# A change to a kernel

A Trainium2 kernel in raw Bass. Each change is traced through the code before it is run; then its result is given, and at the end why.

## The inputs

From the reference program:

~~~python
D_MODEL = 1024
BATCH = 1
SEQ = 256
DEPTH = 1
DEC_BATCH = 8
DEC_SEQ = 1
PAST_LEN = 1024
PAGE_SIZE = 128
H_A = 8
DH_A = 64
Q_BLOCK = 128
FORGET_BIAS = 7.0
H_B = 4
DK_B = 64
DV_B = 128
GLA_RANK = 16
GLA_TAU = 16.0
GLA_CHUNK = 64
N_EXPERTS = 32
TOP_K = 4
D_FF = 1024
SWIGLU_LIMIT = 7.0
SWIGLU_ALPHA = 1.702
MOE_BLOCK = 128
RMS_EPS = 1e-6
W_A = H_A * DH_A
WK_B = H_B * DK_B
WV_B = H_B * DV_B
IN_SIZES = (W_A, W_A, W_A, H_A, WK_B, WK_B, WV_B, WV_B, GLA_RANK, D_MODEL, D_MODEL)
D_IN = sum(IN_SIZES)
kernel_name = "fox_gla_parallel_moe_adaln_step"
_drawn_inputs = setup_inputs
def setup_inputs(seed: int = 0) -> dict:
    key = jax.random.key(seed)
    ks = jax.random.split(key, 40)
    n_pages = PAST_LEN // PAGE_SIZE
    n_phys = (DEC_BATCH * n_pages * 5) // 4
    f32 = jnp.float32
    def nrm(k, shape, scale):
        return jax.random.normal(k, shape, f32) * scale
    L = DEPTH
    d = D_MODEL
    inputs = {
        "x_prompt": nrm(ks[0], (BATCH, SEQ, d), 1.0),
        "x_sample": nrm(ks[1], (DEC_BATCH, DEC_SEQ, d), 1.0),
        "c_prompt": nrm(ks[2], (BATCH, d), 1.0),
        "c_sample": nrm(ks[3], (DEC_BATCH, d), 1.0),
        "cache_k": nrm(ks[4], (L, n_phys, PAGE_SIZE, H_A, DH_A), 1.0),
        "cache_v": nrm(ks[5], (L, n_phys, PAGE_SIZE, H_A, DH_A), 1.0),
        "cache_logf": jax.nn.log_sigmoid(FORGET_BIAS + nrm(ks[6], (L, n_phys, PAGE_SIZE, H_A), 1.0)),
        "state_gla": nrm(ks[7], (L, DEC_BATCH, H_B, DK_B, DV_B), 0.5),
        "page_table": jax.random.permutation(ks[8], n_phys)[:DEC_BATCH * n_pages]
                          .reshape(DEC_BATCH, n_pages).astype(jnp.int32),
        "g_mix": 1.0 + nrm(ks[9], (L, d), 0.01),
        "g_ffn": 1.0 + nrm(ks[10], (L, d), 0.01),
        "g_final": 1.0 + nrm(ks[11], (d,), 0.01),
        "w_ada": nrm(ks[12], (L, d, 6 * d), 0.5 * d ** -0.5),
        "b_ada": nrm(ks[13], (L, 6 * d), 0.01),
        "w_in": nrm(ks[14], (L, d, D_IN), d ** -0.5),
        "b_f": FORGET_BIAS + nrm(ks[15], (L, H_A), 0.5),
        "w_alpha": nrm(ks[16], (L, GLA_RANK, WK_B), GLA_RANK ** -0.5),
        "b_alpha": nrm(ks[17], (L, WK_B), 0.5),
        "g_gla": 1.0 + nrm(ks[18], (L, WV_B), 0.01),
        "w_branch": nrm(ks[19], (L, W_A + WV_B, d), W_A ** -0.5),
        "w_o": nrm(ks[20], (L, d, d), d ** -0.5),
        "w_router": nrm(ks[21], (L, d, N_EXPERTS), d ** -0.5),
        "b_router": nrm(ks[22], (L, N_EXPERTS), 0.01),
        "w_gu": nrm(ks[23], (L, N_EXPERTS, d, 2 * D_FF), d ** -0.5),
        "b_gu": nrm(ks[24], (L, N_EXPERTS, 2 * D_FF), 0.01),
        "w_d": nrm(ks[25], (L, N_EXPERTS, D_FF, d), D_FF ** -0.5),
        "b_d": nrm(ks[26], (L, N_EXPERTS, d), 0.01),
    }
    return inputs
def setup_inputs(seed=0):
    import zlib
    import numpy as np
    out = dict(_drawn_inputs(seed))
    spreads = {}
    factors = {'cache_k': 6.706,
     'cache_v': 5.467,
     'cache_logf': 200.0,
     'g_mix': 3.969,
     'g_ffn': 13.88,
     'g_final': 187.055,
     'g_gla': 30.05,
     'b_router': 24.821,
     'b_gu': 100.561,
     'b_d': 200.0}
    for name, (base, spread) in spreads.items():
        noise = np.random.default_rng([zlib.crc32(name.encode()), seed]).standard_normal(out[name].shape)
        drawn = base * np.exp(spread * noise) if base else spread * noise
        out[name] = __import__('jax').numpy.asarray(drawn.astype(out[name].dtype))
    for name, factor in factors.items():
        out[name] = (out[name] * factor).astype(out[name].dtype)
    return out
~~~

## The kernel

This version passes the check below. Parts that the changes do not touch are left out, as marked.

~~~python
from contextlib import ExitStack
import concourse.bass as bass
import numpy as np
from concourse import mybir
F32 = mybir.dt.float32
I32 = mybir.dt.int32
U32 = mybir.dt.uint32
ALU = mybir.AluOpType
ACT = mybir.ActivationFunctionType
AX_X = mybir.AxisListType.X
P = 128
D = 1024
# ... lines 13 to 18 left out
HB, DK, DV = 4, 64, 128
CH = 64
NCH = TP // CH
PAGES, PAGE, N_PHYS = 8, 128, 80
NE, TOPK, FF = 32, 4, 1024
# ... lines 24 to 28 left out
EPS = 1e-6
LIMIT, ALPHA = 7.0, 1.702
SCALE = DH ** -0.5
TAU = 16.0
NEG = -1e30
EXP_CLAMP = 80.0
QA, KA, VA, FA = 0, 512, 1024, 1536
QB, KB, VB = 1544, 1800, 2056
RB, ALR, GA, GB = 2568, 3080, 3096, 4120
TOK_TILES = [(0, 128), (128, 128), (256, 8)]
RING = ("ada0:0 ada1:1 ada2:2 ada3:3 qa:4 ka:5 K0:0 va:1 K1:2 fqk:3 K2:4 K3:0 vb:5 K4:2 rb:1 K5:4 K6:3 ga0:0 K7:5 "
        "ga1:2 ada4:4 ada5:1 ada6:3 V0:0 V1:5 V2:4 V3:1 state:3 gb0:0 V4:5 V5:4 V6:1 V7:2 ada7:5 gb1:4 ada8:1 ada9:2 "
        "ada10:3 ada11:5 wb0:0 wb1:1 wo0:2 wo1:3")
ITEMS = [pair.split(":")[0] for pair in RING.split()]
SLOT_OF = {pair.split(":")[0]: int(pair.split(":")[1]) for pair in RING.split()}
WIN = {"qa": (QA, 512), "ka": (KA, 512), "va": (VA, 512), "fqk": (QB, 512), "vb": (VB, 512),
       "rb": (RB, 512), "ga0": (GA, 512), "ga1": (GA + 512, 512), "gb0": (GB, 512), "gb1": (GB + 512, 512)}
SLOTS = 6
SLOT = 512 * KT
# ... lines 48 to 53 stand in the diff
N_SMALL = 800
def decoder_step(nc, x_prompt, x_sample, c_prompt, c_sample, cache_k, cache_v, cache_logf, state_gla,
                 page_table, g_mix, g_ffn, g_final, w_ada, b_ada, w_in, b_f, w_alpha, b_alpha, g_gla,
                 w_branch, w_o, w_router, b_router, w_gu, b_gu, w_d, b_d,
                 y_prompt, y_sample, k_prompt, v_prompt, logf_prompt, gla_prompt,
                 k_sample, v_sample, logf_sample, gla_sample):
    with ExitStack() as ctx:
        def sb(name, shape, dt=F32):
            return ctx.enter_context(nc.sbuf_tensor(name, shape, dt))
        def sem(name):
            return ctx.enter_context(nc.semaphore(name))
        ps = ctx.enter_context(nc.psum_tensor("ps", [P, 8, 512], F32))
        ring = sb("ring", [P, SLOTS, SLOT])
        ident = sb("ident", [P, P])
        ones = sb("ones", [P, P])
        before = sb("before", [P, P])
        after = sb("after", [P, P])
        causal = sb("causal", [P, 2 * P])
        keep_s_le_t = sb("keep_s_le_t", [P, CH])
# ... lines 73 to 83 left out
        hT = sb("hT", [P, KT, T])
        tok = sb("tok", [P, 3, D])
        zone = sb("zone", [P, 10560])
        k_tok = sb("k_tok", [P, 3, WA])
        v_tok = sb("v_tok", [P, 2, WA])
        oT = sb("oT", [P, 4, T])
# ... lines 90 to 96 left out
        rows_512 = sb("rows_512", [P, 512])
        def part(base, rows, off, *dims):
            n = int(np.prod(dims))
            ap = base[rows, off:off + n]
            if len(dims) == 2:
                return ap.rearrange("p (a b) -> p a b", b=dims[1])
            if len(dims) == 3:
                return ap.rearrange("p (a b c) -> p a b c", b=dims[1], c=dims[2])
            return ap
        ALLP = slice(0, P)
        q_dram = nc.dram_tensor("q_dram", [NS, WA], F32).ap()
        vb_dram = nc.dram_tensor("vb_dram", [NS, HB * DV], F32).ap()
        qT = part(zone, ALLP, 0, 4, T)
        kT = part(zone, ALLP, 1056, 4, T)
        vT = part(zone, ALLP, 2112, 4, T)
        qbT = part(zone, ALLP, 3168, 2, T)
        kbT = part(zone, ALLP, 3696, 2, T)
        vbT = part(zone, ALLP, 4224, 4, T)
        rbT = part(zone, ALLP, 5280, 4, T)
        gaT = [k_tok[:, :, :].rearrange("p a b -> p (a b)")[:, m * T:(m + 1) * T] if m < 4 else part(zone, ALLP, 6336 + (m - 4) * T if m < 6 else 1056 + (m - 6) * T, T)
               for m in range(KT)]
        gbT = part(zone, ALLP, 8448, KT, T)
        past_lf = tok[:, 0, 0:512].rearrange("p (a j) -> p a j", j=PAGES)
        past_suffix = tok[:, 0, 512:1024].rearrange("p (a j) -> p a j", j=PAGES)
        vec_rows = part(zone, slice(0, N_VEC), 0, P)
        k_new_rows, v_new_rows = k_tok[0:NS, 2, :], k_tok[32:32 + NS, 2, :]
        al_x = part(zone, ALLP, 6336, 2, T)
        al_d = part(zone, ALLP, 6864, 2 * NCH, CH)
        al_b = part(zone, ALLP, 7376, 2 * NCH, CH)
        e_q = part(zone, ALLP, 7888, 2 * NCH, CH)
        e_k = part(zone, ALLP, 8400, 2 * NCH, CH)
        e_b = part(zone, ALLP, 8912, 2 * NCH, CH)
        q_rows = part(zone, slice(0, NS), 9936, WA)
        moving = part(zone, ALLP, 9424, HB, TP)
        attn_flat = attn[:, :, :].rearrange("p a b -> p (a b)")
        k_flat = k_tok[:, :, :].rearrange("p a b -> p (a b)")
        mod_rows = rows_512[:, :]
        q_first = tok[:, :, :].rearrange("p a (b c) -> p (a b) c", c=WA)
        q_last = oT[:, :, :].rearrange("p a b -> p (a b)")[:, 0:2 * WA].rearrange("p (b c) -> p b c", c=WA)
        fT = part(attn_flat, slice(0, HA), 384, T)
        f_nabs = part(attn_flat, slice(0, HA), 648, T)
        alrT = part(attn_flat, slice(32, 48), 912, T)
        masked = rows_512[:, :]
        kd_tok = tok[:, 0, 0:512].rearrange("p (i c k) -> p i c k", i=2, c=NCH)
        stack = tok[:, 1:3, :].rearrange("p a b -> p (a b)").rearrange("p (c h v) -> p c h v", c=NCH, h=HB)
        c_rows = hT[0:9, :, :].rearrange("p a b -> p (a b)")[:, 0:D]
        junk = hT[:, :, :].rearrange("p a b -> p (a b)")[:, D + 64:2 * D + 64]
        rstd_diag = attn[:, 0, :].rearrange("p (t c) -> p t c", t=3)
        al_nabs = part(zone, ALLP, 8400, 2, T)
        ob_sq = part(zone, ALLP, 2112, 4, T)
        ob_rs = ob_sq
        obT = part(zone, ALLP, 0, 4, T)
        vb_rows = rows_512[0:NS, :]
        lf_rows = gla_S[0:NS * PAGES, :, :, :].rearrange("p a b c -> p (a b c)")
        acc = part(zone, ALLP, 0, KT, T)
        xg = part(zone, ALLP, 2112, KT, 4, CAP)
        gate_hid = part(zone, ALLP, 4160, 2 * FF)
        gate_v = part(zone, ALLP, 4160, FF)
        hid = part(zone, ALLP, 5184, FF)
        b_gu_rows = part(zone, ALLP, 6208, 2 * FF)
        pick = part(zone, ALLP, 8256, 2, 4, PCAP)
        put = part(zone, ALLP, 8704, 3, 4, CAP)
        putT = part(zone, ALLP, 9472, 2, T)
        place = part(zone, ALLP, 10000, 3, NE)
        gates = part(zone, ALLP, 10096, 3, NE)
        w_r = part(attn_flat, ALLP, 0, KT, NE)
        b_d_sb = k_flat[0:NE, 0:D]
        gatesT = k_flat[0:NE, D:D + T]
        logitsT = gatesT
        sq_zone = part(zone, ALLP, 0, KT, T)
# ... lines 167 to 174 stand in the diff
            off = at[0]
            at[0] += int(np.prod(dims))
            assert at[0] <= N_SMALL, at[0]
            return part(small, slice(0, rows), off, *dims)
        ssq = tiny(P, 3)
        rstd = tiny(P, 3)
        row_max = tiny(P, 16)
        row_sum = tiny(P, 16)
        row_inv = tiny(P, 16)
        b_last = tiny(P, 2 * NCH)
        la_new = tiny(P, 2, NS)
        qb_new = tiny(P, 2, NS, 2)
        qk_new = tiny(P, HA, NS)
        s_new = tiny(P, HA, NS)
        f_diag = tiny(NS, HA, NS)
        f_new = tiny(P, HA, NS)
        dec_max = tiny(P, HA * NS)
        dec_top = tiny(P, HA * NS)
        dec_diag = tiny(HA * NS, HA * NS)
# ... lines 194 to 198 left out
        logits = part(attn_flat, ALLP, 1024, 3, NE)
        rest = part(attn_flat, ALLP, 1120, 3, NE)
        chosen = part(attn_flat, ALLP, 1216, 3, NE)
        top8 = part(attn_flat, ALLP, 1312, 3, 8)
        keys8 = part(attn_flat, ALLP, 1336, 3, 8)
        xs_gain = part(attn_flat, ALLP, 256, KT, NS)
        b_r = part(attn_flat, ALLP, 320, NE)
        wr_gain = part(attn_flat, ALLP, 648, KT, NE)
        logit_bias = part(attn_flat, ALLP, 904, 3, NE)
        sq_sum = part(zone, ALLP, 2112, T)
# ... lines 209 to 211 left out
        row_t = attn_flat[:, 384:384 + T]
        landed = [sem(f"landed{s}") for s in range(SLOTS)]
# ... lines 214 to 218 left out
        named = {}
        def sig(name):
            if name not in named:
                named[name] = sem("s_" + name)
            return named[name]
        v_index, a_index, q_index = {}, {}, {}
        freed = {}
        slot_count = [0] * SLOTS
        landing = {}
        for item in ITEMS:
            s = SLOT_OF[item]
            slot_count[s] += 16 * (PAGES // 2 if item[0] in "KV" else 1)
            landing[item] = (s, slot_count[s])
        def slot_before(item):
            n = ITEMS.index(item)
            earlier = [other for other in ITEMS[:n] if SLOT_OF[other] == SLOT_OF[item]]
            return earlier[-1] if earlier else None
        def slot_ap(item):
            return ring[:, landing[item][0], :]
# ... lines 238 to 248 stand in the diff
            i = int(item[1:])
            return (i, n) if item[0] == "K" else (4 * (i // 4) + n % 4, 2 * (i % 4) + n // 4)
        def load_pages(eng, item, half, done, slot_free):
            slot = landing[item][0]
            rows = (cache_k if item[0] == "K" else cache_v)[0].rearrange("n s h d -> n s (h d)")
            order = range(half * PAGES // 2, (half + 1) * PAGES // 2)
            at_ = [b * PAGES + j for b, j in (page_of(item, n) for n in order)]
            pages = [eng.value_load(pages_row[0:1, a:a + 1], min_val=0, max_val=N_PHYS - 1) for a in at_]
            eng.wait_ge(*slot_free)
            for j, page in zip(order, pages):
                eng.dma_start(ring[:, slot, j * WA:(j + 1) * WA],
                              rows[bass.ds(page, 1), :, :].rearrange("a s c -> (a s) c")).then_inc(done, 16)
        block = ctx.enter_context(nc.Block())
        @block.tensor
        def _(pe):
            def vector_bank(ahead=0):
                n = len(v_index) + ahead
                if n >= 3:
                    pe.wait_ge(vector_free, n - 2)
# ... lines 268 to 302 left out
            for k in range(KT):
                bank = vector_bank()
                for t, (t0, tn) in enumerate(TOK_TILES):
                    ins = transpose(bank[:, t0:t0 + tn], tok[0:tn, t, k * P:(k + 1) * P])
                vector_filled(ins, f"xT{k}")
            def modulate(first, bank, n_parts):
                for n in n_parts:
                    item = f"ada{first + n}"
                    arrived(pe, item)
                    w = slot_ap(item)[:, 0:4096].rearrange("p (k c) -> p k c", k=2)
                    for kk in range(2):
                        for q in range(4):
                            ins = pe.matmul(bank[32 * q:32 * q + 32, :], cT[:, 2 * n + kk, :],
                                            w[:, kk, q * 512:(q + 1) * 512], start=(n == 0 and kk == 0),
                                            stop=(n == 3 and kk == 1), skip_group_check=True)
                    if n < 3:
                        release(ins, item)
                    else:
                        ins.then_inc(sig(f"mod{first // 4}_full"), 1)
                        freed[item] = (sig(f"mod{first // 4}_full"), 1)
# ... lines 323 to 338 left out
            def project(item, col, width, name, last=False, free=True):
                w = slot_ap(item)[:, 0:WIN[item][1] * KT].rearrange("p (k c) -> p k c", k=KT)
                c0 = col - WIN[item][0]
                bank = scalar_bank()
                for k in range(KT):
                    if name == "q0":
                        pe.wait_ge(sig("h_even" if k % 2 == 0 else "h_odd"), k // 2 + 1)
                    ins = pe.matmul(bank[0:width, 0:T], w[:, k, c0:c0 + width], hT[:, k, :],
                                    start=(k == 0), stop=(k == KT - 1))
                scalar_filled(ins, name)
                if last and free:
                    freed[item] = (scalar_full, len(a_index))
            def tiles(item, first, name, numbers, free=True):
                for i in numbers:
                    project(item, WIN[item][0] + first + i * P, P, f"{name}{i}",
                            last=(first + (i + 1) * P == WIN[item][1]), free=free)
# ... lines 355 to 376 left out
            for k in range(KT):
                pe.matmul(bank[0:HA, 0:T], w_f[:, k, :], hT[:, k, :], start=(k == 0), stop=(k == KT - 1),
                          skip_group_check=True)
                ins = pe.matmul(bank[32:48, 0:T], w_alr[:, k, :], hT[:, k, :], start=(k == 0), stop=(k == KT - 1),
# ... lines 381 to 449 left out
            def pair_scores(i):
                banks = [vector_bank(), vector_bank(ahead=1)]
                last = [None, None]
                for t in range(2):
                    c0, n = (0, P) if t == 0 else (P, 2 * P)
                    for f in range(2):
                        half = slice(64 * f, 64 * f + 64)
                        pe.matmul(banks[f][:, c0:c0 + n], qT[half, i, t * P:(t + 1) * P], kT[half, i, 0:n],
                                  start=True, stop=False)
                    for f in range(2):
                        half, row = slice(64 * f, 64 * f + 64), 64 * f + 2 * i + f
                        last[f] = pe.matmul(banks[f][:, c0:c0 + n], ident[half, row:row + 1].to_broadcast([64, P]),
                                            neg_cum[half, 0:n], start=False, stop=True)
                for f in range(2):
                    vector_filled(last[f], f"scores{2 * i + f}")
# ... lines 465 to 487 left out
            def gate_tile():
# ... lines 489 to 491 left out
                project(item, WIN[item][0] + m * P, P, f"{item}_{m}", last=(m == 3))
# ... lines 493 to 543 left out
            for c2 in range(2):
                bank = scalar_bank()
                for c in (2 * c2, 2 * c2 + 1):
                    for h in range(HB):
                        i, other = h // 2, 64 - 64 * (h % 2)
                        c0 = (c % 2) * 256 + i * DV
                        ins = pe.matmul(bank[other:other + 64, c0:c0 + DV], vbT[:, h, c * CH:(c + 1) * CH],
# ... lines 551 to 554 left out
            for i in range(2):
                banks, last = [vector_bank(), vector_bank(ahead=1)], [None, None]
                for c in range(NCH):
                    for f in range(2):
                        half, other = slice(64 * f, 64 * f + 64), slice(64 - 64 * f, 128 - 64 * f)
                        last[f] = pe.matmul(banks[f][other, c * CH:(c + 1) * CH], e_k[half, i * NCH + c, :],
                                            e_q[half, i * NCH + c, :], start=True, stop=True)
                for f in range(2):
                    vector_filled(last[f], f"A{i}{f}")
            pe.wait_ge(sig("kd"), 1)
            banks, last = [scalar_bank(), scalar_bank(ahead=1)], [None, None]
            for i in range(2):
                for c in range(NCH):
                    for f in range(2):
                        half, other = slice(64 * f, 64 * f + 64), slice(64 - 64 * f, 128 - 64 * f)
                        c0 = (i * NCH + c) * 64
                        last[f] = pe.matmul(banks[f][other, c0:c0 + 64], al_d[half, i * NCH + c, :],
                                            ident[half, 64 * f:64 * f + 64], start=True, stop=True)
            for f in range(2):
                scalar_filled(last[f], f"kd_tok{f}")
# ... lines 575 to 577 left out
            for i in range(2):
                banks, last = [vector_bank(), vector_bank(ahead=1)], [None, None]
                for c in range(NCH):
                    for f in range(2):
                        half, other = slice(64 * f, 64 * f + 64), slice(64 - 64 * f, 128 - 64 * f)
                        last[f] = pe.matmul(banks[f][half, c * DV:(c + 1) * DV], kd_tok[other, i, c, :],
                                            stack[other, c, 2 * i + f, :], start=True, stop=True)
                for f in range(2):
                    vector_filled(last[f], f"kv{i}{f}")
            for i in range(4, NS):
                cached_values(i)
            def gla_output(h):
                other = slice(64 - 64 * (h % 2), 128 - 64 * (h % 2))
                bank = vector_bank()
                for c in range(NCH):
                    rows = other if c == 0 else ALLP
                    ins = pe.matmul(bank[:, c * CH:(c + 1) * CH], stack[rows, c, h, :],
                                    moving[rows, h, c * CH:(c + 1) * CH], start=True, stop=True)
# ... lines 596 to 630 left out
            pe.wait_ge(sig("oT"), 1)
            wb = [slot_ap(f"wb{n}")[:, 0:4096].rearrange("p (k c) -> p k c", k=4) for n in range(2)]
            for m in range(KT):
                for n, src in enumerate((oT[:, :, :], obT)):
                    if m == 0 and n == 1:
                        pe.wait_ge(sig("gla_done"), 1)
# ... lines 637 to 669 left out
            def token_squares(sq, last):
                for t, (t0, tn) in enumerate(TOK_TILES):
                    pe.matmul(ps[0:tn, 5, 96 + t:97 + t], sq[:, t0:t0 + tn], ones[:, 0:1],
                              start=False, stop=last, skip_group_check=True)
                return pe.matmul(ps[:, 5, 99:99 + NS], ones[:, :], sq[:, TP:T],
                                 start=False, stop=last, skip_group_check=True)
            for m in range(KT):
                bank = vector_bank()
                for k in range(KT):
                    ins = pe.matmul(bank[:, 0:T], wo[k // 4][:, k % 4, m * P:(m + 1) * P], hT[:, k, :],
# ... lines 680 to 689 left out
            token_squares(sq_zone[:, KT - 1, :], True).then_inc(sig("x1_sums"), 1)
# ... lines 691 to 737 left out
            def gather(q, cold):
                pe.wait_ge(sig("pick_ready"), q + 1)
                for i in range(KT // 2):
                    if i >= 2:
                        pe.wait_ge(sig("read"), q * 10 + (i - 1))
                    elif not cold:
                        pe.wait_ge(sig("read"), q * 10 + (i - 1))
                    bank = ps[:, 6 + i % 2, :]
                    for kk in range(2):
                        k = 2 * i + kk
                        for t in range(2):
                            ins = pe.matmul(bank[:, kk * 4 * PCAP:(kk + 1) * 4 * PCAP], tok[:, t, k * P:(k + 1) * P],
# ... lines 750 to 752 left out
            def gather_half(par):
                if par == 0:
                    pe.wait_ge(sig("pick_ready"), 1)
                for i in range(2):
                    if par:
                        pe.wait_ge(sig("read"), 1 + i)
                    bank = ps[:, 6 + i, :]
                    for kk in range(4):
                        k = 4 * i + kk
                        for t in range(2):
                            ins = pe.matmul(bank[:, kk * 2 * PCAP:(kk + 1) * 2 * PCAP], tok[:, t, k * P:(k + 1) * P],
                                            pick[:, t, 2 * par:2 * par + 2, :].rearrange("p e s -> p (e s)"),
                                            start=(t == 0), stop=(t == 1))
                    ins.then_inc(sig("filled"), 1)
            def expert_slot(kind, i, n, edge):
                _, slot, value = expert_load(kind, i, n, edge)
                pe.wait_ge(landed[slot], value)
                return ring[:, slot, :]
            def gate_up(q, par, edge, cold, half_by_half=False):
                n = q * 2 + par
                if not cold:
                    if par == 0:
                        pe.wait_ge(sig("rows_ready"), q + 1)
# ... lines 776 to 785 stand in the diff
                        pe.wait_ge(sig("read"), 1 + s // 2 + 2 * par)
                    elif par == 0:
                        pe.wait_ge(sig("read"), q * 10 + (s + 1))
                    for kk in range(2):
# ... lines 790 to 802 stand in the diff
                    if par == 0 or first:
                        pe.wait_ge(sig("read"), q * 10 + (3 + 2 * par + g))
                    if par == 1:
                        pe.wait_ge(sig("added"), q * KT + (7 + g))
                    for k in range(4):
                        ins = transpose(ps[:, 6 + g, k * P:(k + 1) * P], hid[:, (4 * g + k) * P:(4 * g + k + 1) * P])
                    ins.then_inc(sig("filled"), 1)
            def turn_put(q):
                pe.wait_ge(sig("put_ready"), q + 1)
                for par in range(2):
                    pe.wait_ge(sig("read"), q * 10 + (7 + par))
                    for t, (t0, tn) in enumerate(TOK_TILES):
                        ins = transpose(ps[:, 6 + par, t0:t0 + tn],
                                        put[0:tn, t, 2 * par:2 * par + 2, :].rearrange("p e s -> p (e s)"))
                    ins.then_inc(sig("filled"), 1)
            def down(q, par, edge, cold):
                n = q * 2 + par
                if not cold:
                    pe.wait_ge(sig("ye_ready"), n)
                for s in range(2):
                    pe.wait_ge(sig("read"), q * 10 + (5 + 2 * par + s))
                    w = [expert_slot("dn", 2 * s + j, n, edge)[:, 0:4096].rearrange("p (k c) -> p k c", k=4)
                         for j in range(2)]
                    for kk in range(4):
                        k = 4 * s + kk
                        for c in range(2):
                            for j in range(2):
                                ins = pe.matmul(ps[64 * j:64 * j + CAP, 4 + c, :], hidT[:, k, j * CAP:(j + 1) * CAP],
                                                w[j][:, kk, c * 512:(c + 1) * 512],
                                                start=(k == 0), stop=(k == KT - 1), skip_group_check=True)
                                if kk == 3 and c == 1:
                                    ins.then_inc(sig("slots_used"), 1)
            def combine(q, last):
                pe.wait_ge(sig("ye_ready"), q * 2 + 2)
                pe.wait_ge(sig("read"), q * 10 + 10)
                for m in range(KT):
                    if m >= 2:
                        pe.wait_ge(sig("added"), q * KT + (KT + m - 1))
                    elif not last:
                        pe.wait_ge(sig("read"), q * 10 + (15 + m))
                    for par in range(2):
                        ins = pe.matmul(ps[:, 6 + m % 2, 0:T], ye_tok[par][:, m * P:(m + 1) * P], putT[:, par, :],
                                        start=(par == 0), stop=(par == 1))
                    ins.then_inc(sig("summed"), 1)
            def quad(q, first, last, cold):
                gate_up(q, 0, first, cold)
                if first:
                    if cold:
                        gather_half(1)
                        turn_gates()
                    gate_up(q, 1, False, False, cold)
                    turn_hidden(q, 0, cold, first)
                    if cold:
                        output_bias()
                else:
                    down(q - 1, 1, False, False)
                    turn_hidden(q, 0, cold, first)
                    combine(q - 1, False)
                    gate_up(q, 1, False, False)
                down(q, 0, False, cold)
                turn_hidden(q, 1, cold, first and not cold)
                turn_put(q)
                if not last:
                    gather(q + 1, False)
            def one_round(rnd):
                q = rnd * QUADS
                cold = isinstance(rnd, int)
                if not cold:
                    pe.wait_ge(sig("added"), q * KT + KT)
                if cold:
# ... lines 873 to 875 left out
                quad(q, True, False, cold)
# ... lines 877 to 889 left out
            for g in range(2):
                pe.wait_ge(sig("yT"), 4 * g + 4)
                for t, (t0, tn) in enumerate(TOK_TILES):
                    bank = scalar_bank()
                    for k in range(4):
                        ins = transpose(bank[0:tn, k * P:(k + 1) * P], hT[:, 4 * g + k, t0:t0 + tn])
                    scalar_filled(ins, f"y_tok{t}{g}")
        @block.scalar
        def _(act):
# ... lines 899 to 915 left out
            def copy_out(dst, name, rows=P, cols=T, func=ACT.Copy, scale=1.0):
                bank = take(name)
                src = bank[0:rows, 0:cols]
# ... lines 919 to 930 left out
            for t, (t0, tn) in enumerate(TOK_TILES):
                if t:
                    act.wait_ge(sig("ssq"), t)
                nc.scalar.activation(junk[0:tn, :], tok[0:tn, t, :], ACT.Square,
# ... lines 935 to 944 left out
            for k in range(1, KT, 2):
                nc.scalar.activation(hT[:, k, 0:TP], hT[:, k, 0:TP], ACT.Identity, bias=modT[:, k, 0:1],
# ... lines 947 to 960 left out
            def token_rows(name, t):
                dst = k_tok if name == "k" else v_tok
                out = dst[:, t, :] if t < 2 else k_new_rows if name == "k" else v_new_rows
                copy_out(out, f"{name}_tok{t}", rows=TOK_TILES[t][1], cols=512)
# ... lines 965 to 1026 left out
            for off in (6336, 1056):
                late = part(zone, ALLP, off, 2 * T)
# ... lines 1029 to 1056 left out
            for n in range(4):
                t, g = n // 2, n % 2
                act.wait_ge(sig("h2_full"), n + 1)
                nc.scalar.activation(tok[:, t, g * 512:(g + 1) * 512], ps[:, H2_BANKS[n], :], ACT.Copy,
# ... lines 1061 to 1063 left out
            def take_gathered(q):
                for i in range(KT // 2):
                    act.wait_ge(sig("filled"), q * 10 + (i + 1))
                    for kk in range(2):
                        k = 2 * i + kk
                        ins = nc.scalar.activation(
                            xg[:, k, :, 0:PCAP],
                            ps[:, 6 + i % 2, kk * 4 * PCAP:(kk + 1) * 4 * PCAP].rearrange("p (e s) -> p e s", s=PCAP),
                            ACT.Identity, bias=modT[:, 24 + k, 0:1], scale=gain2[:, k, 0:1])
                    ins.then_inc(sig("read"), 1)
            def take_half(par):
                for i in range(2):
                    act.wait_ge(sig("filled"), 2 * par + i + 1)
                    for kk in range(4):
                        k = 4 * i + kk
                        ins = nc.scalar.activation(
                            xg[:, k, 2 * par:2 * par + 2, 0:PCAP],
                            ps[:, 6 + i, kk * 2 * PCAP:(kk + 1) * 2 * PCAP].rearrange("p (e s) -> p e s", s=PCAP),
# ... lines 1082 to 1095 left out
            def take_output(q, par, last):
                act.wait_ge(sig("slots_used"), down_done(q * 2 + par, last))
                for c in range(2):
                    ins = nc.scalar.activation(ye_tok[par][:, c * 512:(c + 1) * 512], ps[:, 4 + c, :], ACT.Copy)
                ins.then_inc(sig("ye_ready"), 1)
            def quad(q, first, last):
                sigmoid(q, 0)
                if not first:
# ... lines 1104 to 1109 left out
                if not last:
                    take_gathered(q + 1)
            def one_round(rnd):
                q = rnd * QUADS
                if isinstance(rnd, int):
# ... lines 1115 to 1123 left out
            act.wait_ge(sig("gla_stored"), 32)
# ... lines 1125 to 1134 left out
            for g in range(2):
                for t, (t0, tn) in enumerate(TOK_TILES):
                    copy_out(tok[0:tn, t, g * 512:(g + 1) * 512], f"y_tok{t}{g}", rows=tn, cols=512)
        @block.vector
        def _(dve):
# ... lines 1140 to 1181 left out
            for k in range(KT):
                ins = V.tensor_tensor(hT[:, k, :], xT[:, k, :], take("rstd")[:, 0:T], ALU.mult)
# ... lines 1184 to 1188 left out
            chain(V.tensor_tensor(hT[:, :, TP:T], hT[:, :, TP:T], gain1[:, :, 1:9], ALU.mult))
            chain(V.tensor_tensor(hT[:, :, TP:T], hT[:, :, TP:T], modT[:, 0:KT, 1:9], ALU.add))
            for k in range(0, KT, 2):
                V.tensor_scalar(hT[:, k, 0:TP], hT[:, k, 0:TP], gain1[:, k, 0:1], modT[:, k, 0:1], ALU.mult,
# ... lines 1193 to 1367 left out
            for s in range(10):
# ... lines 1369 to 1393 left out
                if s % 2 == 1 and s >= 3:
                    i = (s - 3) // 2
                    give(V.tensor_copy(oT[:, i, 0:TP], take(f"o{i}")[:, 0:TP]), f"o{i}")
# ... lines 1397 to 1449 left out
            for f in range(2):
                half = slice(64 * f, 64 * f + 64)
                ins = V.tensor_tensor(oT[half, :, TP:T], o_new[half, :, :], inv4[half, :, f, :], ALU.mult)
            ins.then_inc(sig("oT"), 1)
# ... lines 1454 to 1466 left out
            ins.then_inc(sig("gla_done"), 1)
            modulation(1)
            dve.wait_ge(scalar_free, a_index["gb1_3"])
            for m in range(KT):
                give(V.tensor_tensor(hT[:, m, :], take(f"y0_{m}")[:, 0:T], gaT[m], ALU.mult), f"y0_{m}")
                give(V.tensor_tensor(gbT[:, m, :], take(f"y1_{m}")[:, 0:T], gbT[:, m, :], ALU.mult), f"y1_{m}",
                     then_read=True)
                ins = V.tensor_tensor(hT[:, m, :], hT[:, m, :], gbT[:, m, :], ALU.add)
# ... lines 1475 to 1512 left out
            dve.wait_ge(sig("x1_sums"), 1)
# ... lines 1514 to 1541 left out
            chain(V.tensor_reduce(rounds_f[:, 0:1], bank[:, 3 * NE:4 * NE], AX_X, ALU.max))
            for t in range(2):
                ins = V.scalar_tensor_tensor(out=place[:, t, :], in0=bank[:, t * NE:(t + 1) * NE], scalar=1.0,
                                             in1=chosen[:, t, :], op0=ALU.add, op1=ALU.mult)
            chain(ins)
            chain(V.tensor_scalar(place[:, 0:2, :], place[:, 0:2, :], -1.0, None, ALU.add))
            def set_pick(q):
                for t in range(2):
                    ins = V.tensor_tensor(pick[:, t, :, :], slots_iota[:, :].unsqueeze(1).to_broadcast([P, 4, PCAP]),
                                          place[:, t, bass.ds(q * 4, 4)].unsqueeze(2).to_broadcast([P, 4, PCAP]),
                                          ALU.is_equal)
                ins.then_inc(sig("pick_ready"), 1)
            def set_put(q, qq):
                dve.wait_ge(sig("filled"), q * 10 + 4)
                dve.wait_ge(sig("pick_ready"), q + 1)
                for t in range(2):
                    V.tensor_tensor(put[:, t, :, 0:PCAP], pick[:, t, :, :],
                                    gates[:, t, bass.ds(qq * 4, 4)].unsqueeze(2).to_broadcast([P, 4, PCAP]), ALU.mult)
                V.tensor_tensor(put[0:NS, 2, :, PCAP:CAP], ident[0:NS, 0:NS].unsqueeze(1).to_broadcast([NS, 4, NS]),
                                gates[0:NS, 2, bass.ds(qq * 4, 4)].unsqueeze(2).to_broadcast([NS, 4, NS]), ALU.mult)\
                    .then_inc(sig("put_ready"), 1)
            def swiglu(q, par, first, after_turn=None):
                n = q * 2 + par
                dve.wait_ge(sig("slots_used"), gate_up_done(n, first))
                V.tensor_scalar(gate_v, ps[:, 0:2, :].rearrange("p a b -> p (a b)"),
                                LIMIT, None, ALU.min).then_inc(sig("gate_ready"), 1)
                if after_turn is not None:
                    dve.wait_ge(sig("filled"), after_turn)
                V.tensor_scalar(hid, ps[:, 2:4, :].rearrange("p a b -> p (a b)"),
                                LIMIT, -LIMIT, ALU.min, ALU.max).then_inc(sig("up_clipped"), 1)
                dve.wait_ge(sig("up_clipped"), n + 1)
                V.scalar_tensor_tensor(out=hid, in0=hid, scalar=1.0, in1=gate_v, op0=ALU.add, op1=ALU.mult)\
                    .then_inc(sig("up_times_gate"), 1)
                dve.wait_ge(sig("up_times_gate"), n + 1)
                dve.wait_ge(sig("sig_ready"), n + 1)
                V.tensor_tensor(hid, hid, sig_v, ALU.mult).then_inc(sig("hid_ready"), 1)
            def add_quad(q):
                for m in range(KT):
                    dve.wait_ge(sig("summed"), q * KT + (KT + m + 1))
                    V.tensor_tensor(acc[:, m, :], acc[:, m, :], ps[:, 6 + m % 2, 0:T], ALU.add)\
                        .then_inc(sig("added"), 1)
            def quad(q, qq, first, last, cold):
                swiglu(q, 0, first)
                set_put(q, qq)
                if first:
# ... lines 1587 to 1589 left out
                if not last:
                    set_pick(qq + 1)
                if cold:
                    output_bias()
                swiglu(q, 1, False, q * 10 + 6 if first else None)
                if not last:
                    set_rows(qq + 1)
            def one_round(rnd):
                q = rnd * QUADS
                cold = isinstance(rnd, int)
                if not cold:
# ... lines 1601 to 1605 left out
                if cold:
# ... lines 1607 to 1610 left out
                quad(q, 0, True, False, cold)
# ... lines 1612 to 1651 left out
            for k in range(KT):
                V.scalar_tensor_tensor(out=hT[:, k, :], in0=xT[:, k, :], scalar=vec["g_final"][:, k:k + 1],
                                       in1=row_t, op0=ALU.mult, op1=ALU.mult).then_inc(sig("yT"), 1)
        @block.sync
        def _(sp):
# ... lines 1657 to 1659 left out
            def load(item):
                earlier = slot_before(item)
                if item[0] not in "KV" and earlier is not None:
                    sp.wait_ge(*freed[earlier])
                    if earlier == "state":
                        sp.wait_ge(sig("state_stored"), 16)
                s, _ = landing[item]
                dst = ring[:, s, :]
                if item[0:3] == "ada":
                    a = int(item[3:])
                    part_no, kp = a // 4, a % 4
                    sp.dma_start(dst[:, 0:4096].rearrange("p (k c) -> p k c", k=2),
                                 w_ada[0].rearrange("(k p) c -> p k c", p=P)[
                                     :, 2 * kp:2 * kp + 2, part_no * 2048:(part_no + 1) * 2048])\
                        .then_inc(landed[s], 16)
                elif item == "qa":
                    for c, done in ((0, landed[s]), (256, sig("qa_second"))):
                        sp.dma_start(dst[:, 0:512 * KT].rearrange("p (k c) -> p k c", k=KT)[:, :, c:c + 256],
                                     w_in[0].rearrange("(k p) c -> p k c", p=P)[:, :, QA + c:QA + c + 256])\
                            .then_inc(done, 16)
                elif item in WIN:
                    c0, n_cols = WIN[item]
                    sp.dma_start(dst[:, 0:n_cols * KT].rearrange("p (k c) -> p k c", k=KT),
                                 w_in[0].rearrange("(k p) c -> p k c", p=P)[:, :, c0:c0 + n_cols])\
                        .then_inc(landed[s], 16)
                elif item[0] in "KV":
                    b = int(item[1:])
                    if not loaded_pages[0]:
                        sp.wait_ge(sig("pages"), 32)
                        loaded_pages[0] = True
                    load_pages(sp, item, 0, landed[s], freed[earlier])
                elif item == "state":
                    sp.dma_start(dst[:, 0:NS * 2 * DV].rearrange("p (a v) -> p a v", v=DV),
                                 state_gla[0].rearrange("b (i f) k v -> (f k) (b i) v", f=2))\
                        .then_inc(landed[s], 16)
                else:
                    w = w_branch if item[1] == "b" else w_o
                    r = int(item[2:])
                    sp.dma_start(dst[:, 0:4096].rearrange("p (k c) -> p k c", k=4),
                                 w[0].rearrange("(k p) c -> p k c", p=P)[:, 4 * r:4 * r + 4, :])\
                        .then_inc(landed[s], 16)
            def store(dst, src):
                sp.dma_start(dst, src).then_inc(sig("stored_early"), 16)
            for item in ITEMS:
                load(item)
                if item == "ada0":
                    sp.dma_start(tok[:, 0:2, :], x_prompt[0].rearrange("(t p) d -> p t d", p=P))\
                        .then_inc(sig("x_tok"), 16)
                    sp.dma_start(tok[0:NS, 2, :], x_sample.rearrange("b s d -> (b s) d"))\
                        .then_inc(sig("x_tok"), 16)
                if item == "K0":
                    w_in_rows = w_in[0].rearrange("(k p) c -> p k c", p=P)
                    for col, n, at in ((FA, HA, 0), (ALR, 16, HA * KT)):
                        sp.dma_start(thin[:, at:at + KT * n].rearrange("p (k c) -> p k c", k=KT),
                                     w_in_rows[:, :, col:col + n]).then_inc(sig("thin_columns"), 16)
                if item == "ga0":
                    sp.wait_ge(vector_free, v_index["f_tok"])
                    sp.wait_ge(scalar_free, a_index["v_tok2"])
                    for src, new, d_p, d_s in ((k_tok, k_new_rows, k_prompt, k_sample),
                                               (v_tok, v_new_rows, v_prompt, v_sample)):
                        store(d_p[0, 0].rearrange("(t p) h d -> p t (h d)", p=P), src[:, 0:2, :])
                        store(d_s[0].rearrange("b s h d -> (b s) (h d)"), new)
                    store(logf_prompt[0, 0].rearrange("(t p) h -> p t h", p=P), f_tok[:, 0:2, :])
# ... lines 1723 to 1740 stand in the diff
                        sp.wait_ge(sig("slots_used"), number + (1 - SLOTS))
                    s, e = i // 2, pair * 2 + i % 2
                    if kind == "gu":
                        src, k = gu[bass.ds(e, 1), :, 2 * s:2 * s + 2, :], 2
                    else:
                        src, k = dn[bass.ds(e, 1), :, 4 * s:4 * s + 4, :], 4
                    sp.dma_start(ring[:, slot, 0:4096].rearrange("p (k c) -> p k c", k=k),
                                 src.rearrange("e p k c -> (e p) k c")).then_inc(landed[slot], 16)
# ... lines 1749 to 1755 stand in the diff
                    load_expert("dn", n + p, p, False)
                load_expert("dn", n + (PAIRS - 1), PAIRS - 1, True)
            load_round(0)
            sp.wait_ge(sig("rounds"), 1)
            rounds = sp.value_load(rounds_i[0:1, 0:1], min_val=1, max_val=MAX_ROUNDS)
            with sp.If(rounds > 1):
                with sp.Fori(1, rounds) as rnd:
                    load_round(rnd)
            for g in range(2):
                cols = slice(g * 512, (g + 1) * 512)
                sp.wait_ge(scalar_free, a_index[f"y_tok1{g}"])
                sp.dma_start(y_prompt[0].rearrange("(t p) d -> p t d", p=P)[:, :, cols], tok[:, 0:2, cols])\
                    .then_inc(sig("stored"), 16)
                sp.wait_ge(scalar_free, a_index[f"y_tok2{g}"])
                sp.dma_start(y_sample.rearrange("b s d -> (b s) d")[:, cols], tok[0:NS, 2, cols])\
                    .then_inc(sig("stored"), 16)
            sp.wait_ge(sig("stored_early"), 16 * 6)
            sp.wait_ge(sig("stored"), 64)
        @block.gpsimd
        def _(pool):
# ... lines 1776 to 1829 left out
            for i in range(2):
                nc.gpsimd.dma_start(gla_prompt[0, 0, 2 * i:2 * i + 2].rearrange("f k v -> (f k) v"),
                                    gla_S[:, NCH - 1, i, :]).then_inc(sig("gla_stored"), 16)
# ... lines 1833 to 1840 left out
            pool.wait_ge(sig("gla_stored"), 32)
            pool.wait_ge(sig("state_stored"), 16)
_INS = ["x_prompt", "x_sample", "c_prompt", "c_sample", "cache_k", "cache_v", "cache_logf", "state_gla",
        "page_table", "g_mix", "g_ffn", "g_final", "w_ada", "b_ada", "w_in", "b_f", "w_alpha", "b_alpha",
        "g_gla", "w_branch", "w_o", "w_router", "b_router", "w_gu", "b_gu", "w_d", "b_d"]
_OUTS = [(1, TP, D), (NS, 1, D), (1, 1, TP, HA, DH), (1, 1, TP, HA, DH), (1, 1, TP, HA), (1, 1, HB, DK, DV),
         (1, NS, 1, HA, DH), (1, NS, 1, HA, DH), (1, NS, 1, HA), (1, NS, HB, DK, DV)]
def kernel(**inputs):
# ... lines 1849 to 1852 left out
    for name in _INS:
        a = np.ascontiguousarray(inputs[name])
        arrays[f"in_{name}"] = a
        args.append(nc.dram_tensor(f"in_{name}", a.shape, mybir.dt.from_np(a.dtype), kind="ExternalInput").ap())
    for i, shape in enumerate(_OUTS):
        args.append(nc.dram_tensor(f"out_{i}", shape, F32, kind="ExternalOutput").ap())
# ... lines 1859 to 1861 left out
~~~

## The check

Each version is built for the chip and then run in the instruction-level simulator with its race detector on. The run must end, and the outputs must be finite and agree with the reference within bounds. A version can fail by a data race, a semaphore race, a deadlock, NaN or inf, wrong values, a read of memory that it has not written, or a refusal by the build. The simulator fills memory that was never written with NaN and refuses most reads of bytes that still belong to an earlier tile.

## Change 1, to the kernel above

~~~diff
--- before.py
+++ after.py
@@ -48,6 +48,7 @@
 H2_BANKS = (0, 1, 6, 7)
 LAST = ["gb1", "ada11", "wb0", "wb1", "wo0", "wo1"]
 EXPERT_SLOTS = [SLOT_OF[item] for item in LAST]
+SPARES = 2
 VEC_ROWS = {"b_ada": (0, 48), "g_mix": (48, 8), "g_ffn": (56, 8), "g_final": (64, 8), "g_gla": (72, 4),
             "b_alpha": (76, 2)}
 N_VEC = 78
@@ -167,8 +168,17 @@
         hidT = oT[:, :, :].rearrange("p a b -> p (a b)")[:, 0:KT * P].rearrange("p (k c) -> p k c", c=P)
         sig_v = attn_flat[:, 0:FF]
         ye_tok = [v_tok[:, :, :].rearrange("p a b -> p (a b)"), gla_S[:, :, :, :].rearrange("p a b c -> p (a b c)")]
-        spare = [[gate_hid[:, c * 512:(c + 1) * 512] for c in range(4)],
-                 [ye_tok[c // 2][:, (c % 2) * 512:(c % 2 + 1) * 512] for c in range(4)]]
+        hT_flat = hT[:, :, :].rearrange("p a b -> p (a b)")
+        oT_flat = oT[:, :, :].rearrange("p a b -> p (a b)")
+        put_512 = part(zone, ALLP, 8704, 512)
+        spare = {6: [[(gate_hid, 0, 2 * FF)], [(ye_tok[0], 0, FF), (ye_tok[1], FF, FF)]],
+                 7: [[(hT_flat, 0, 2 * FF)], [(zone, 0, 2 * FF)]],
+                 5: [[(oT_flat, 0, FF), (tok[:, 2, :], FF, FF)],
+                     [(attn_flat, 0, FF), (rows_512, FF, 512), (put_512, FF + 512, 512)]]}
+        def spare_columns(i, kk, c):
+            for home, c0, width in spare[i][kk]:
+                if c0 <= c * 512 < c0 + width:
+                    return home[:, c * 512 - c0:(c + 1) * 512 - c0]
         expert_row = dec_scores[:, :, :].rearrange("p a b -> p (a b)")[:, 0:4 * CAP].rearrange("p (e c) -> p e c", c=CAP)
         at = [0]
         def tiny(rows, *dims):
@@ -238,11 +248,12 @@
         def arrived(eng, item):
             eng.wait_ge(landed[landing[item][0]], landing[item][1])
         def gate_up_done(n, first):
-            return n * 12 + (8 if first else 4)
+            return n * 12 + (8 if first else 4) - SPARES
         def down_done(n, last):
-            return n * 12 + (12 if last else 20)
+            return n * 12 + (12 if last else 20) - SPARES
         def expert_load(kind, i, n, edge):
             at_ = (i if edge else i - 4) if kind == "gu" else (8 + i if edge else 16 + i)
+            at_ -= 0 if kind == "gu" and edge and isinstance(n, int) and n == 0 else SPARES
             slot = EXPERT_SLOTS[at_ % SLOTS]
             return n * 12 + at_, slot, (n * 2 + (at_ // SLOTS + 1)) * 16 + slot_count[slot]
         def page_of(item, n):
@@ -776,10 +787,11 @@
                     pe.wait_ge(sig("up_clipped"), n)
                     gate_bias(par, range(4))
                 for s in range(4):
-                    in_spare = cold and edge and s == 3
-                    if in_spare:
-                        pe.wait_ge(sig("spare_landed"), 48)
-                    w = [None if in_spare and j == 0 else
+                    in_spare = [cold and edge and 2 * s + j >= 8 - SPARES for j in range(2)]
+                    for j in range(2):
+                        if in_spare[j]:
+                            pe.wait_ge(sig(f"spare{2 * s + j}_landed"), 16 * sum(len(h) for h in spare[2 * s + j]))
+                    w = [None if in_spare[j] else
                          expert_slot("gu", 2 * s + j, n, edge)[:, 0:4096].rearrange("p (k c) -> p k c", k=2)
                          for j in range(2)]
                     if cold or (par == 1 and half_by_half):
@@ -790,13 +802,11 @@
                         k = 2 * s + kk
                         for c in range(4):
                             for j in range(2):
-                                rows = spare[kk][c] if w[j] is None else w[j][:, kk, c * 512:(c + 1) * 512]
+                                rows = spare_columns(2 * s + j, kk, c) if in_spare[j] else w[j][:, kk, c * 512:(c + 1) * 512]
                                 ins = pe.matmul(ps[64 * j:64 * j + CAP, c, :], xg[:, k, 2 * par + j, :], rows,
                                                 start=False, stop=(k == KT - 1), skip_group_check=True)
-                                if kk == 1 and c == 3:
+                                if kk == 1 and c == 3 and not in_spare[j]:
                                     ins.then_inc(sig("slots_used"), 1)
-                                if cold and edge and s == 0 and kk == 1 and c == 2 and j == 0:
-                                    ins.then_inc(landed[EXPERT_SLOTS[0]], 16)
             def turn_hidden(q, par, cold, first):
                 pe.wait_ge(sig("hid_ready"), q * 2 + (par + 1))
                 for g in range(2):
@@ -1723,18 +1733,29 @@
                     store(logf_sample[0].rearrange("b s h -> (b s) h"), f_tok[0:NS, 2, :])
             gu = w_gu[0].rearrange("e (k p) c -> e p k c", p=P)
             dn = w_d[0].rearrange("e (k p) c -> e p k c", p=P)
-            def load_spare():
-                sp.wait_ge(sig("gla_done"), 1)
-                sp.wait_ge(sig("gla_stored"), 32)
-                for out, k, c0, width in ((gate_hid, 6, 0, 2 * FF), (ye_tok[0], 7, 0, FF), (ye_tok[1], 7, FF, FF)):
-                    sp.dma_start(out, w_gu[0, 0, k * P:(k + 1) * P, c0:c0 + width]).then_inc(sig("spare_landed"), 16)
+            def load_spare(i, kk, n):
+                home, c0, width = spare[i][kk][n]
+                k = 2 * (i // 2) + kk
+                sp.dma_start(home[:, 0:width], w_gu[0, i % 2, k * P:(k + 1) * P, c0:c0 + width])\
+                    .then_inc(sig(f"spare{i}_landed"), 16)
+            def load_whole_spare(i):
+                for kk in range(2):
+                    for n in range(len(spare[i][kk])):
+                        load_spare(i, kk, n)
             def load_expert(kind, n, pair, edge, phase_one=False):
                 for i in range(8 if kind == "gu" else 4):
                     number, slot, _ = expert_load(kind, i, n, edge)
-                    if phase_one and i == 2:
-                        load_spare()
-                    if phase_one and i == 6:
-                        continue
+                    if phase_one and kind == "gu" and edge:
+                        if i == 2:
+                            sp.wait_ge(sig("gla_done"), 1)
+                            sp.wait_ge(sig("gla_stored"), 32)
+                            load_whole_spare(6)
+                        if i == 6:
+                            continue
+                        if i == 7:
+                            sp.wait_ge(sig("x1_sums"), 1)
+                            load_whole_spare(7)
+                            continue
                     if phase_one and number < SLOTS:
                         sp.wait_ge(*freed[LAST[number]])
                     else:
@@ -1749,7 +1770,7 @@
             def load_round(rnd):
                 n, phase_one = rnd * PAIRS, isinstance(rnd, int)
                 load_expert("gu", n, 0, True, phase_one)
-                load_expert("gu", n + 1, 1, False)
+                load_expert("gu", n + 1, 1, False, phase_one)
                 load_expert("dn", n, 0, False)
                 with sp.Fori(1, PAIRS - 1) as p:
                     load_expert("gu", n + (p + 1), p + 1, False)
~~~

### Trace

1. The diff, in order.
- Constant `SPARES = 2` is added.
- `spare` becomes a table for loads 6, 7 and 5. Homes are `gate_hid`, `ye_tok`, `hT_flat`, `zone`, `oT_flat`, `tok`, `attn_flat`, `rows_512` and `put_512`, read through `spare_columns`.
- `gate_up_done`, `down_done` and `expert_load` shift by 2, except for the first `gu` load of n = 0.
- `gate_up`: both j of s = 3 come from spares, with waits on `spare6_landed` and `spare7_landed`.
- The matmul loop: spare matmuls no longer increment `slots_used`, and the substitute `landed` increment by the PE goes.
- `load_spare` and `load_expert`: 6 and 7 go to the spares, 7 after `x1_sums`. `load_round` passes `phase_one` to pair 1.

2. Numbering. `EXPERT_SLOTS` is [4, 5, 0, 1, 2, 3]. For n = 0, `gu` edge gives 0..7, of which only 0..5 reach the ring. For n = 1, `at_` is i-6, so the numbers are 6..13. `dn` n = 0 has at_ 14..17. `gu` n = 2 is 24-6+i = 18..25, and `dn` n = 1 is 26..29. If PAIRS is 16, the final `dn` edge is 180+6+i = 186..189, and the next round's `gu` edge starts at 192-2 = 190. There is no gap.

3. Negative `at_`. For n = 1, i = 0, `at_` is -6: slot index 0, value (2 + (-1 + 1))*16 = 32 above `slot_count`. That is the second expert landing in slot 4, since number 6 now really is loaded there. The removed `ins.then_inc(landed[EXPERT_SLOTS[0]], 16)` only replaced the missing load, so its removal agrees. For n = 16, i = 0, `at_` -2 gives index 4 and 32*16. Number 190 = 31*6 + 4 is the 32nd use of that index, so this agrees too.

4. Slot reuse. `sp.wait_ge(sig("slots_used"), number + (1 - SLOTS))` for number 6 asks for 1, and for 11 asks for 6. The PE increments in the order of numbers 0..5, at kk = 1, c = 3, once per j. Number 6 overwrites slot 4 only after load 0's last matmul. The semaphore `landed` cannot confuse numbers 0 and 6, because the PE passes its wait for 0 before it gives the increment that releases 6. This closes.

5. Are spare data and counts right? `load_spare(6, kk, n)` takes expert 0, k = 6 + kk, and `load_spare(7, ...)` expert 1 with the same k. The PE reads `spare_columns(2 * s + j, kk, c)` with 2s+j = 6 or 7. Load 6 has 1 + 2 pieces, waited as 48. Load 7 has 1 + 1, waited as 32. Each wait is the full total on its own semaphore, which the Trainium skill's DMA page asks for. For c = 2 with i = 6, kk = 1, the piece `(ye_tok[1], FF, FF)` gives columns 0:512. This is correct.

6. Are the homes of load 7 free? `hT_flat` columns 0..2047 were read by the `wo` matmuls, and `zone` 0..2047 lies in `sq_zone`, whose last tile, `sq_zone[:, KT - 1, :]`, is read by `token_squares`. Both precede the last `token_squares(...).then_inc(sig("x1_sums"), 1)`, and PE matmuls complete in program order. Sync waits `x1_sums` 1 before the DMA. `acc` shares `zone` 0..2111. Its cold initialisation is `output_bias`, whose vector body is left out but is called after `swiglu(q, 0, first)`. Uses of `hT` or `zone` in left-out lines cannot be judged. Entry 5 of the table is never loaded or read with `SPARES = 2`.

7. Deadlock? Sync issues loads 0..5, waiting `freed[LAST[number]]` up to `wo1`, then `x1_sums`. The PE reaches `x1_sums` without any expert load, judging by the printed lines, so no cycle appears. Load 7 is issued before number 6, and the PE needs load 7 at s = 3 only, so it is not blocked by number 6.

8. Who else reads `slots_used`? `swiglu` opens with `dve.wait_ge(sig("slots_used"), gate_up_done(n, first))`. For n = 0, first = True, the threshold is 0*12 + 8 - 2 = 6. Hand count of the cold `gate_up(0, 0, True, True)`:
- s = 0: loads 0 and 1, count 2.
- s = 1: loads 2 and 3, count 4.
- s = 2: loads 4 and 5, count 6.
- s = 3: `in_spare` is [True, True], and `not in_spare[j]` suppresses both increments, so the count stays 6.

Question: does anything else keep the vector engine from starting before s = 3? The next statement is `V.tensor_scalar(gate_v, ps[:, 0:2, :]...)` with no other wait. `after_turn` is None for par 0. The `hid` read of `ps[:, 2:4, :]` follows likewise.

9. Following that through: after s = 2 the PE still waits for both spares and then issues, for kk = 0, 1, c = 0..3 and j = 0, 1, sixteen matmuls into `ps[64 * j:64 * j + CAP, c, :]`, banks 0..3. They carry k = 6 and 7, the last with `stop=(k == KT - 1)`. The vector engine, released at 6, reads those banks and rows. Neither side waits for the other. Left-out lines before `quad` in the vector stream cannot supply a completion of s = 3 unless a semaphore is raised there, and the printed s = 3 loop raises none. After s = 3 the PE's first visible increments come from later work, such as `gather_half(1)`, which `swiglu` does not await. The Trainium skill's PSUM page says a TensorE write and a VectorE read in one bank and quadrant at once is a collision, and asks for a semaphore guard by bank.

10. A second overlap from the same cause: `gate_v` is `zone` 4160..5183, and `gate_hid`, the home of load 6 kk = 0, is `zone` 4160..6207. The vector write of `gate_v` is unordered with the PE's read of `gate_hid` for k = 6, and `hid`, at 5184..6207, likewise overwrites its upper half. Before the change load 6 was a spare too, but it incremented `slots_used` like the rest, so a threshold of 8 covered all of s = 3.

11. Other thresholds. n = 1 waits 12 + 4 - 2 = 14, and the loads 6..13 all increment, the last at s = 3, so 14 means finished. `down_done(0, False)` is 18, matching 14..17. A later round's n = 16 waits 198, reached by 190..197, all of them ring loads. Only the cold first pair is exposed.

12. Weighing. Renumbering, landing values and spare counts hold. The fault that does not close is the threshold of 6 for the first `swiglu`: it is met one step of s early, on every schedule, and leaves PE writes to banks 0..3 and PE reads of `gate_hid` unordered with vector accesses. Partial sums would also give wrong values, but the race detector should meet the unordered access first. Forecast: a data race on PSUM banks 0..3 or on `gate_hid`.

Verdict before the run: it fails with a data race (chance of passing: 4 in 100).

### Result

The version failed with a data race.

~~~text
PsumBankConflict: PSUM bank conflict (core 0): DVE READ(ps) and the earlier PE WRITE(ps) both use PSUM bank 0, partitions 0-31, and nothing orders them: the earlier instruction is PE instruction #1072 and engine DVE is only synchronized with PE instructions through #1063.
Prior Instruction I-1415 :  PE Matmult out=[dt.float32@ps_set:[[4096, 64], [1, 512]]] in=[dt.float32@v_tok_set:[[1024, 128], [1, 512]], dt.float32@zone_set+3904:[[10560, 128], [1, 64]]] start_tensor_calc=False stop_tensor_calc=True tile_size=(128, 64) tile_position=(0, 0) 
Current Instruction I-5286 : DVE TensorScalarPtr wait:S[s_slots_used]>=6 out=[dt.float32@zone_set+4160:[[10560, 128], [1, 1024]]] in=[dt.float32@ps_set:[[4096, 128], [1, 1024]], 7] op0=AluOpType.min reverse0=False op1=AluOpType.bypass reverse1=False apply_transpose=False is_tensor_scalar_addr=False is_scalar_tensor_tensor=False is_tensor_tensor_scan=False negate_second_output=False  update:S[s_gate_ready]++1
~~~

## Trying a fix

Steps 8 and 9 found it. DVE's wait is `s_slots_used>=6`, reading bank 0; PE's I-1415 is the s = 3 write with k = 7, j = 0, c = 0: its rows are `v_tok`, its `xg` offset is 3904. PE #1072 lies past #1063.

~~~diff
--- before.py
+++ after.py
@@ -808,4 +808,6 @@
                                 if kk == 1 and c == 3 and not in_spare[j]:
                                     ins.then_inc(sig("slots_used"), 1)
+                                if in_spare[j] and s == 3 and kk == 1 and c == 3 and j == 1:
+                                    ins.then_inc(sig("spares_used"), 1)
             def turn_hidden(q, par, cold, first):
                 pe.wait_ge(sig("hid_ready"), q * 2 + (par + 1))
@@ -1574,4 +1576,6 @@
                 n = q * 2 + par
                 dve.wait_ge(sig("slots_used"), gate_up_done(n, first))
+                if first and isinstance(n, int):
+                    dve.wait_ge(sig("spares_used"), 1)
                 V.tensor_scalar(gate_v, ps[:, 0:2, :].rearrange("p a b -> p (a b)"),
                                 LIMIT, None, ALU.min).then_inc(sig("gate_ready"), 1)
~~~

The last spare matmul, k = 7, c = 3, j = 1, raises `spares_used` once, and the cold `swiglu` waits for it before touching banks 0..3 or `gate_hid`. PE completes matmuls in order, so all of s = 3 is covered. `slots_used` keeps its numbering, and PE needs nothing from this `swiglu` before the increment. One more semaphore is used. The main remaining risk is a left-out use of `hT` or `zone` 0..2047 that collides with load 7. Chance of passing: 80 in 100.

The patched version passed the check.

The run confirms that one `spares_used` increment, on the last spare matmul, orders all of s = 3 before the cold `swiglu`; the patched version was not run on a chip. This cures the fault. It restores the order that the threshold of 8 gave before the change, and keeps both spares and the renumbering. The risk named for `hT` and `zone` did not show in this check, and the check reported nothing else.

## Why change 1 failed

The deciding rule, from the message and the Trainium skill's PSUM page, is that two engines' accesses to one bank and quadrant need an order. Before the change, the increments of s = 3 on `slots_used` supplied it. The page says that the chip raises PSUM_COLLISION where such accesses happen at once, and that colliding reads mostly return wrong data. A read that falls before s = 3 would take incomplete sums. A chip would be harmed (not run).

The trace in hindsight. Step 8 decided it, and step 9 named the kind of pair reported, PE writes against the `gate_v` read. The patched version bears out, in the simulator, the renumbering, landing values and spare counts of steps 2 to 5 and 11, and the homes and the absence of deadlock in steps 6 and 7, which leaned partly on left-out lines. Whether that run took a second round is not printed, so what steps 2, 3 and 11 say of n = 16 and number 190 rests on their counting alone. The second overlap, step 10's `gate_hid` against `gate_v` and `hid`, was not the reported pair; the same added wait orders it in the patched version.

To carry over. When work is taken off a counting semaphore and its thresholds are lowered to match, list every waiter of that semaphore and check that each one which relied on the removed increments for completion of that work, not just for slot reuse, has another wait for it.
